# A change to a kernel

A Trainium2 kernel in raw Bass. Each change is traced through the code before it is run; then its result is given, and at the end why.

## The inputs

From the reference program:

~~~python
D_MODEL = 1024
BATCH = 1
SEQ = 256
DEPTH = 1
HEAD_DIM = 64
SB_HEADS = (D_MODEL // 2) // HEAD_DIM
DIFF_HEADS = (D_MODEL // 2) // (2 * HEAD_DIM)
SB_WIDTH = SB_HEADS * HEAD_DIM
DIFF_WIDTH = DIFF_HEADS * 2 * HEAD_DIM
MIX_WIDTH = SB_WIDTH + DIFF_WIDTH
IN_WIDTH = 3 * MIX_WIDTH
D_FF = -(-8 * D_MODEL // (3 * 256)) * 256
Q_BLOCK = 128
ROPE_THETA = 10000.0
NORM_EPS = 1e-6
SUBLN_EPS = 1e-5
DEPTH_2 = 2
N_Q_HEADS = 8
N_KV_HEADS = 2
Q_PER_KV = N_Q_HEADS // N_KV_HEADS
WINDOW = 128
ATTN_BLOCK = 128
ATTN_Q_WIDTH = N_Q_HEADS * HEAD_DIM
ATTN_KV_WIDTH = N_KV_HEADS * HEAD_DIM
N_RET_HEADS = 8
RET_KEY_DIM = 32
RET_VAL_DIM = 64
RET_CHUNK = 128
RET_QK_WIDTH = N_RET_HEADS * RET_KEY_DIM
RET_V_WIDTH = N_RET_HEADS * RET_VAL_DIM
D_FF_DENSE = 2816
N_EXPERTS = 8
TOP_K = 2
D_FF_EXPERT = 1408
N_DENSE_LAYERS = (DEPTH_2 + 1) // 2
N_MOE_LAYERS = DEPTH_2 // 2
IN_WIDTH_2 = sum(IN_SIZES)
DEEPNORM_ALPHA = (2 * DEPTH_2) ** 0.25
DEEPNORM_BETA = (8 * DEPTH_2) ** -0.25
def setup_inputs(seed=0):
    out = dict(first_inputs(seed))
    for name, value in second_inputs(seed + 1).items():
        if name != "x":
            out[name + "_2"] = value
    return out
def setup_inputs(seed=0):
    import zlib
    import numpy as np
    out = dict(_drawn_inputs(seed))
    spreads = {}
    factors = {'diff_q_norm_g': 4.317,
     'diff_k_norm_g': 5.42,
     'lambda_q1': 55.884,
     'lambda_k2': 2.822,
     'diff_subln_g': 4.792,
     'ffn_norm_g': 4.291,
     'ln_emb_g_2': 2.692,
     'ln_emb_b_2': 2.697,
     'b_gate_2': 52.355,
     'sink_logits_2': 61.75,
     'decay_fwd_2': 21.896,
     'decay_bwd_2': 22.016,
     'w_o_attn_2': 2.729,
     'router_b_2': 52.558}
    for name, (base, spread) in spreads.items():
        noise = np.random.default_rng([zlib.crc32(name.encode()), seed]).standard_normal(out[name].shape)
        drawn = base * np.exp(spread * noise) if base else spread * noise
        out[name] = jnp.asarray(drawn.astype(out[name].dtype))
    for name, factor in factors.items():
        out[name] = (out[name] * factor).astype(out[name].dtype)
    return out
~~~

## The kernel

This version passes the check below. Parts that the changes do not touch are left out, as marked.

~~~python
import math
from contextlib import ExitStack
import numpy as np
import concourse.bass as bass
from concourse import mybir
F32 = mybir.dt.float32
F32R = mybir.dt.float32r
U32 = mybir.dt.uint32
ALU = mybir.AluOpType
ACT = mybir.ActivationFunctionType
AX = mybir.AxisListType
P = 128
T = 256
TT = T // P
D = 1024
KT = D // P
# ... lines 17 to 26 left out
LOOP = PAIRS_DENSE - TAIL
# ... lines 28 to 45 left out
RAW_MOE = 2 * RING
# ... lines 47 to 110 left out
def two_blocks(nc, A, const_dram, out):
    with ExitStack() as ctx:
        def sb(name, shape, dt=F32):
            return ctx.enter_context(nc.sbuf_tensor(name, shape, dt))
        def sem(name):
            return ctx.enter_context(nc.semaphore(name))
# ... lines 117 to 124 stand in the diff
        h_lo_t = sb("h_lo_t", [P, 2, T], F32R)
        zeros = sb("zeros", [P, 512], F32R)
        x = sb("x", [P, TT, D])
        gb = sb("gb", [P, 2, D])
        const = sb("const", list(CONST_TABLE.shape))
        small = sb("small", [P, 768])
        scr_at = nc.sbuf_base + (-nc.sbuf_base) % 32
        scr = sb("scr", [P, 16896])
        ps = ctx.enter_context(nc.psum_tensor("ps", [P, 8, 512], F32))
# ... lines 134 to 154 left out
        normed = area(14848, TT, D)
        d_a, d_e = [s_a, area(3072, 4, 384)], [s_b, area(14848, 4, 384)]
        silu_t, hid = area(4096, 2, T), area(4608, 2, T)
# ... lines 158 to 161 left out
        flat = lambda v: v[:, :, :].rearrange("p k t -> p (k t)")
        wd_hi = [None, flat(mt_hi), over("wd_hi2", scr_at, 6144, UNIT)[:, :], over("wd_hi3", scr_at, 10240, UNIT)[:, :]]
        wd_lo = [None, flat(mt_lo), over("wd_lo2", scr_at, 8192, UNIT)[:, :], over("wd_lo3", scr_at, 12288, UNIT)[:, :]]
        wo_hi, wo_lo = over("wo_hi", scr_at, 5888, UNIT)[:, :], over("wo_lo", scr_at, 7936, UNIT)[:, :]
        raw_moe = [raw[:, (U_MOE + k) % RING, :] for k in range(RING)] + [area(at, UNIT) for at in (0, 2048, 4096)]
        wh_moe = [w_hi[:, (U_MOE + k) % RING, :] for k in range(RING)] + [flat(mt_hi)]
        wl_moe = [w_lo[:, (U_MOE + k) % RING, :] for k in range(RING)] + [flat(mt_lo)]
        xg_hi = [over("xg_hi0", scr_at, 6144, 1024), over("xg_hi1", scr_at, 7168, 1024)]
        xg_lo = [over("xg_lo0", scr_at, 8192, 1024), over("xg_lo1", scr_at, 9216, 1024)]
        h_hi_m = over("h_hi_m", scr_at, 10240, FT * P)
        h_lo_m = over("h_lo_m", scr_at, 10240 + FT * P, FT * P)
        y_hi = over("y_hi", scr_at, 10240 + 2 * FT * P, 1024)
        y_lo = over("y_lo", scr_at, 11264 + 2 * FT * P, 1024)
# ... lines 175 to 181 stand in the diff
        spill_told = area(16384, TT, SPILLS, 2)
        spill_of = area(16400, TT, 3, SPILLS, EXPERTS)
        spill_qty = area(16544, TT, 3, SPILLS)
        spill_in = area(16576, TT, 3, EXPERTS)
        spill_on = area(16640, SPILLS, EXPERTS)
        spill_tmp = area(16664, 3, EXPERTS)
# ... lines 188 to 200 left out
        y_mix = area(9984, 2, TT, D)
        merged = area(0, TT, D)
# ... lines 203 to 226 left out
        slot_of = sb("slot_of", [P, 2 * PASSES])[:, :].rearrange("p (e c) -> p e c", c=2)
        spill = sb("spill", [P, 2 * SPILLS], mybir.dt.int32)
        idx_u = sb("idx_u", [P, TT, 8], U32)
        slot_token = sb("slot_token", [P, PASSES], U32)
        x_dram = nc.dram_tensor("x_dram", (T, D), F32, kind="Internal").ap()
        rw_hi = sb("rw_hi", [P, KT * 8], F32R)
        rw_lo = sb("rw_lo", [P, KT * 8], F32R)
        rw_raw = sb("rw_raw", [P, KT * 8])
        rb = tiny(184, 8)
        logit_t = sb("logit_t", [EXPERTS, T])
        spare = tiny(764, 1)
        raw_landed = [sem(f"raw_landed{i}") for i in range(RING)]
        raw_moe_landed = [raw_landed[(U_MOE + k) % RING] for k in range(RING)] + [sem(f"raw_moe_landed{i}") for i in range(RING)]
        hi_ready, lo_ready, unit_used = sem("hi_ready"), sem("lo_ready"), sem("unit_used")
# ... lines 241 to 246 stand in the diff
        x_turned, xg_hi_ready, xg_ready = sem("x_turned"), sem("xg_hi_ready"), sem("xg_ready")
        y_hi_ready, y_ready, pick_ready = sem("y_hi_ready"), sem("y_ready"), sem("pick_ready")
        act_step, dve_step, pool_step = sem("act_step"), sem("dve_step"), sem("pool_step")
        x_landed = [sem(f"x_landed{t}") for t in range(TT)]
        consts_landed, small1_landed = sem("consts_landed"), sem("small1_landed")
        gb_landed, gb_used = sem("gb_landed"), sem("gb_used")
        var_ready, rstd_ready = sem("var_ready"), sem("rstd_ready")
        rows_ready, rows_turned, xt_hi_ready, xt_ready = sem("rows_ready"), sem("rows_turned"), sem("xt_hi_ready"), sem("xt_ready")
        zeroed = sem("zeroed")
        stored = sem("stored")
        S = {}
        def ev(name):
            if name not in S:
                S[name] = sem(name)
            return S[name]
        block = ctx.enter_context(nc.Block())
        class Chain:
            def __init__(self, engine, step):
                self.engine, self.step, self.n = engine, step, 0
            def __call__(self, ins):
                self.n += 1
                ins.then_inc(self.step, 1)
                self.engine.wait_ge(self.step, self.n)
        def wait_evacuated(eng, q):
# ... lines 271 to 276 stand in the diff
        def _(sp):
            sp.dma_start(x[:, 0, :], A["x"][0, 0:P, :]).then_inc(x_landed[0], 16)
            sp.dma_start(ident, const_dram[:, 0:P]).then_inc(ev("ident_landed"), 16)
            sp.dma_start(x[:, 1, :], A["x"][0, P:T, :]).then_inc(x_landed[1], 16)
            first = k_major(A["w_in"][0])[:, :, IN1[0][1]:IN1[0][1] + 256]
            whole = raw[:, 0, :].rearrange("p (k n) -> p k n", k=KT)
# ... lines 283 to 289 left out
            def fill(place, landed, first, second, width):
                for half, src in ((0, first), (1, second)):
                    dst = place[:, half * width:(half + 1) * width]
                    if len(src.shape) == 3:
                        dst = dst.rearrange("p (k n) -> p k n", k=src.shape[1])
                    elif len(src.shape) == 4:
                        dst = dst.rearrange("p (e k n) -> p e k n", e=src.shape[1], k=src.shape[2])
                    sp.dma_start(dst, src).then_inc(landed, 16)
# ... lines 298 to 329 left out
            def load_moe(m, e):
# ... lines 331 to 345 left out
                dst = raw_moe[m % RAW_MOE][:, 0:rows * width].rearrange("p (k n) -> p k n", n=width)
                sp.dma_start(dst[:, 0:2], v[:, 0:2]).then_inc(raw_moe_landed[m % RAW_MOE], 16)
                sp.dma_start(dst[:, 2:], v[:, 2:]).then_inc(raw_moe_landed[m % RAW_MOE], 16)
# ... lines 349 to 372 left out
        def _(pool):
# ... lines 374 to 379 left out
            def load_norm(n):
                if n:
                    pool.wait_ge(gb_used, n)
                for i, v in enumerate(norms[n]):
                    if v is not None:
                        pool.dma_start(gb[:, i, :], row(v, D)).then_inc(gb_landed, 16)
# ... lines 386 to 389 left out
            pool.wait_ge(unit_used, 2)
# ... lines 391 to 470 left out
        def _(act):
            link = Chain(act, act_step)
            A_ = nc.scalar.activation
            def split_hi(u, slot, count):
                act.wait_ge(raw_landed[slot], count * 32)
                if not (isinstance(u, int) and u < RING):
                    act.wait_ge(unit_used, u - RING + 1)
                A_(w_hi[:, slot, :], raw[:, slot, :], ACT.Copy).then_inc(hi_ready, 1)
            def split_to(u, dst, used):
                act.wait_ge(raw_landed[u % RING], (u // RING + 1) * 32)
                act.wait_ge(unit_used, used)
                A_(dst, raw[:, u % RING, :], ACT.Copy).then_inc(hi_ready, 1)
# ... lines 483 to 485 left out
            def evac(u, q, dst, src, func=ACT.Copy):
                act.wait_ge(unit_used, u + 1)
                A_(dst, src, func).then_inc(evacuated[q % 2], 1)
            def fetch_table(func):
                A_(spare, table("ones")[:, 0:1], func)
            def take_turned(n, t, half):
                act.wait_ge(rows_turned, 4 * n + 2 * t + half + 1)
                A_(xt_hi[:, 4 * half:4 * half + 4, t * P:(t + 1) * P],
                   ps[:, 2 + 2 * t + half, :].rearrange("p (k s) -> p k s", k=4), ACT.Copy).then_inc(xt_hi_ready, 1)
# ... lines 495 to 505 left out
            def first_norm():
# ... lines 507 to 511 left out
                A_(w_hi[:, 0, 0:1024], raw[:, 0, 0:1024], ACT.Copy).then_inc(ev("first_hi"), 1)
# ... lines 513 to 517 left out
                A_(w_hi[:, 0, 1024:2048], raw[:, 0, 1024:2048], ACT.Copy).then_inc(hi_ready, 1)
                take_turned(0, 1, 0)
                take_turned(0, 1, 1)
            def root(n, src, dst):
                act.wait_ge(ev("group_var"), n + 1)
                A_(dst, src, ACT.Sqrt).then_inc(ev("group_root"), 1)
# ... lines 524 to 526 left out
            def unit1(n):
# ... lines 528 to 531 left out
                dst = {"q": qT[:, 2 * second:2 * second + 2, :], "k": kT[:, 2 * second:2 * second + 2, :],
# ... lines 533 to 548 left out
            def sb_pv(g):
                act.wait_ge(ev("sb_pv"), g + 1)
                A_(mt_hi[:, 2 * g:2 * g + 2, :], ps[:, 6 + g, :].rearrange("p (k t) -> p k t", k=2), ACT.Copy).then_inc(ev("sb_mt_hi"), 1)
# ... lines 552 to 558 left out
            def d_t(_):
                for i in range(2):
                    act.wait_ge(ev("d_turned"), i + 1)
                    A_(dqkT[i], ps[:, 2 + 2 * i:4 + 2 * i, :].rearrange("p b (k t) -> p (b k) t", k=2), ACT.Copy).then_inc(ev("d_copied"), 1)
# ... lines 563 to 570 left out
            def d_x(g):
                act.wait_ge(ev("d_probs_turned"), g + 1)
                A_(s_c[:, 2:4, :], ps[:, 6:8, 0:384], ACT.Copy).then_inc(ev("d_probsT"), 1)
            def d_norm(_):
                for b in range(2):
                    act.wait_ge(ev("d_out_turned"), b + 1)
                    A_(mt_hi[:, 4 + 2 * b:6 + 2 * b, :], ps[:, 2 + b, :].rearrange("p (k t) -> p k t", k=2), ACT.Copy).then_inc(ev("d_mt_hi"), 1)
            def wo(n):
                act.wait_ge(unit_used, U_WO + n + 1)
# ... lines 580 to 582 left out
                act.wait_ge(ev("lam_sums"), 1)
                A_(lam2, lam2, ACT.Exp).then_inc(ev("lam_exp"), 1)
            tasks = {"unit": unit1, "sb_z": sb_z, "sb_cum": sb_cum, "sb_pv": sb_pv, "rot": rot, "d_t": d_t, "d_s": d_s,
                     "d_p": lambda g: None, "d_x": d_x, "d_pv": lambda g: None, "d_rows": lambda _: root(2, ss[:, 0:8], rs[:, 0:8]),
                     "d_norm": d_norm, "wo_half": lambda n: None, "wo": wo}
            for name, n in ORDER1:
# ... lines 589 to 598 stand in the diff
                split_hi(u + 2 + RING, (s0[0] + 2) % RING, count[2])
            def counts(u0, extra):
                return [(u0 + j + RING) // RING + 1 + extra for j in range(3)]
            def ffn(u0, q0, h0):
                with act.Fori(0, LOOP) as i:
                    ffn_pair(u0 + i * 3, (u0, q0), h0 + i * 2, [i + c for c in counts(u0, 0)])
# ... lines 605 to 612 stand in the diff
                    if i + 1 < TAIL:
                        split_to(ut + 3 * i + 5, wd_hi[i + 1], ut)
                fetch_table(ACT.Sqrt)
                split_to(ut + 3 * TAIL + 2, w_hi[:, (u0 + 2) % RING, :], ut + 2 * TAIL + 1)
            norm(1)
            ffn(U_FFN1, Q_FFN1, H_FFN1)
            norm(2, fetch=False)
            def mixer(l):
                U, Q = U_MIX[l], Q_MIX[l]
                def evac_wide(n, tiles=range(TT)):
                    done = [evacuated[(Q + n - 1 + t) % 2] for t in range(TT)]
                    for t in tiles:
                        if t:
                            act.wait_ge(unit_used, U + n + 1)
# ... lines 627 to 629 left out
                        if n == 8:
                            A_(vr[:, t, :], src, ACT.Copy).then_inc(done[t], 1)
                        else:
                            A_(sg[:, n // 10, t, :], src, ACT.Silu).then_inc(done[t], 1)
                def unit(n):
                    src = ps[:, (Q + n) % 2, :]
                    two = src.rearrange("p (t c) -> p t c", t=2)
                    if n == 0:
                        evac_wide(1, [0])
                        act.wait_ge(unit_used, U + 1)
# ... lines 640 to 643 left out
                    else:
                        act.wait_ge(unit_used, U + n + 1)
                    done = evacuated[(Q + n) % 2]
                    if n in (2, 3):
                        A_(qaT[:, 2 * n - 4:2 * n - 2, :], two, ACT.Copy).then_inc(done, 1)
                    elif n == 4:
# ... lines 650 to 652 left out
                        A_(va, src[:, T:2 * T].rearrange("p (t c) -> p t c", t=2), ACT.Copy).then_inc(done, 1)
                    elif n == 5:
                        A_(qrT, two, ACT.Copy).then_inc(done, 1)
                    elif n == 6:
                        A_(krT, two, ACT.Copy, scale=32 ** -0.5).then_inc(done, 1)
# ... lines 658 to 683 left out
                def gqa_t(g):
                    act.wait_ge(ev("g_turned"), 2 * l + g + 1)
                    A_(g_t, ps[:, 2:6, :].rearrange("p h (k t) -> p h k t", k=2), ACT.Copy).then_inc(ev("g_probsT"), 1)
                def gqa_out(_):
                    for b in range(2):
                        act.wait_ge(ev("attn_turned"), 2 * l + b + 1)
                        A_(mt_hi[:, 2 * b:2 * b + 2, :], ps[:, 2 + b, :].rearrange("p (k t) -> p k t", k=2), ACT.Copy).then_inc(ev("attn_hi"), 1)
# ... lines 691 to 693 left out
                def ret_t(b):
                    act.wait_ge(ev("ret_turned"), 2 * l + b + 1)
                    A_(mt_hi[:, 4 + 2 * b:6 + 2 * b, :], ps[:, 2 + b, :].rearrange("p (k t) -> p k t", k=2), ACT.Copy).then_inc(ev("ret_hi"), 1)
                def merge(c):
                    for b in (2 * c, 2 * c + 1):
                        act.wait_ge(ev("merged_turned"), 4 * l + b + 1)
                        A_(xt_hi[:, 2 * b:2 * b + 2, :], ps[:, 2 + b, :].rearrange("p (k t) -> p k t", k=2), ACT.Copy).then_inc(ev("merged_hi"), 1)
# ... lines 701 to 728 left out
            A_(rw_hi[:, :], rw_raw[:, :], ACT.Copy).then_inc(ev("router_hi"), 1)
# ... lines 730 to 732 left out
            A_(logit_t[:, :], ps[0:EXPERTS, 2, 0:T], ACT.Copy).then_inc(ev("logit_t"), 1)
            act.wait_ge(ev("top_diff"), 1)
            A_(tw[:, :, 0:1], tw[:, :, 0:1], ACT.Exp).then_inc(ev("top_exp"), 1)
            def split_moe(m):
# ... lines 737 to 741 left out
                act.wait_ge(unit_used, U_MOE + m - W_MOE + 1 if m >= W_MOE else U_MIX[1] + 23)
                A_(wh_moe[s][:, 0:width], raw_moe[k][:, 0:width], ACT.Copy).then_inc(hi_ready, 1)
            def take_rows(e, half, bank):
                act.wait_ge(x_turned, 2 * e + half + 1)
                A_(xg_hi[e % 2][:, half * 512:half * 512 + 512], ps[:, bank, :], ACT.Copy).then_inc(xg_hi_ready, 1)
            def expert(e):
                m, u = PER_EXPERT * e, U_MOE + PER_EXPERT * e
                more = e + 1 < PASSES
                def silu(c):
                    act.wait_ge(unit_used, u + 4 * c + 2)
                    n = CHUNKS[c][1]
                    A_(silu_m[:, 0:n], ps[:, 0, 0:n], ACT.Silu).then_inc(silued, 1)
                def take_hidden(c):
                    act.wait_ge(hid_turned, 3 * e + c + 1)
                    first, n = DOWN_TILES[c]
                    A_(h_hi_m[:, first * P:(first + n) * P], ps[:, 0 if c == 2 else 2, 0:n * P], ACT.Copy).then_inc(hid_hi_m, 1)
                def take_y(c):
                    act.wait_ge(unit_used, u + 17 + c)
                    A_(y_hi[:, c * 512:c * 512 + 512], ps[:, 3 - 2 * c, :], ACT.Copy).then_inc(y_hi_ready, 1)
# ... lines 761 to 813 left out
        def _(dve):
            link = Chain(dve, dve_step)
            TTo, TS, STT, CP = nc.vector.tensor_tensor, nc.vector.tensor_scalar, nc.vector.scalar_tensor_tensor, nc.vector.tensor_copy
            def split_lo(u, slot):
                dve.wait_ge(hi_ready, u + 1)
                TTo(w_lo[:, slot, :], raw[:, slot, :], w_hi[:, slot, :].bitcast(F32), ALU.subtract).then_inc(lo_ready, 1)
# ... lines 820 to 825 left out
            def low_of(dst_lo, dst_hi, bank, wait_for, count, done):
                dve.wait_ge(wait_for, count)
                TTo(dst_lo, ps[:, bank, :].rearrange("p (k t) -> p k t", k=2), dst_hi.bitcast(F32), ALU.subtract).then_inc(done, 1)
            def part_stats(t, c):
                return nc.vector.bn_stats(stats[:, t, c, :], x[:, t, c * 512:(c + 1) * 512])
            def norm(n, rms=False, turned=True, ready=None, begun=0, early=(), after=()):
# ... lines 832 to 836 left out
                def head(t):
                    link(nc.vector.bn_aggr(mv[:, t, :], stats[:, t, :, :]))
                    if rms:
                        link(TTo(ms[:, t:t + 1], mv[:, t, 0:1], mv[:, t, 0:1], ALU.mult))
                        TS(ms[:, t:t + 1], ms[:, t:t + 1], mv[:, t, 1:2], RMS_EPS, ALU.add, ALU.add).then_inc(var_ready, 1)
                    else:
                        TS(ms[:, t:t + 1], mv[:, t, 1:2], LN_EPS, None, ALU.add).then_inc(var_ready, 1)
                def tail(t):
                    dve.wait_ge(rstd_ready, 2 * n + t + 1)
                    link(nc.vector.reciprocal(rstd[:, t:t + 1], rstd[:, t:t + 1]))
                    for c in (slice(0, 512), slice(512, D)):
                        if rms:
                            STT(normed[:, t, c], x[:, t, c], rstd[:, t:t + 1], gb[:, 0, c], ALU.mult, ALU.mult).then_inc(rows_ready, 1)
                        else:
                            link(STT(x[:, t, c], x[:, t, c], mv[:, t, 0:1], gb[:, 0, c], ALU.subtract, ALU.mult))
                            STT(x[:, t, c], x[:, t, c], rstd[:, t:t + 1], gb[:, 1, c], ALU.mult, ALU.add).then_inc(rows_ready, 1)
                def low(t, half):
                    if turned:
                        dve.wait_ge(xt_hi_ready, 4 * n + 2 * t + half + 1)
                        k, s = slice(4 * half, 4 * half + 4), slice(t * P, (t + 1) * P)
                        TTo(xt_lo[:, k, s], ps[:, 2 + 2 * t + half, :].rearrange("p (k s) -> p k s", k=4),
                            xt_hi[:, k, s].bitcast(F32), ALU.subtract).then_inc(xt_ready, 1)
# ... lines 859 to 882 left out
            def group_rstd(n, eps, width, groups):
                TS(ss[:, 0:groups], ss[:, 0:groups], 1.0 / width, eps, ALU.mult, ALU.add).then_inc(ev("group_var"), 1)
# ... lines 885 to 888 left out
            def take_low(t, half):
                dve.wait_ge(xt_hi_ready, 2 * t + half + 1)
                k, s = slice(4 * half, 4 * half + 4), slice(t * P, (t + 1) * P)
                TTo(xt_lo[:, k, s], ps[:, 2 + 2 * t + half, :].rearrange("p (k s) -> p k s", k=4),
                    xt_hi[:, k, s].bitcast(F32), ALU.subtract).then_inc(xt_ready, 1)
            def first_norm():
# ... lines 895 to 899 left out
                TS(ms[:, 0:1], ms[:, 0:1], mv[:, 0, 1:2], RMS_EPS, ALU.add, ALU.add).then_inc(var_ready, 1)
                dve.wait_ge(gb_landed, 16)
                dve.wait_ge(x_landed[1], 16)
                for t in range(TT):
                    if t:
                        dve.wait_ge(ev("second_squared"), 1)
                        TS(ms[:, 1:2], ss[:, 0:1], 1.0 / D, RMS_EPS, ALU.mult, ALU.add).then_inc(var_ready, 1)
# ... lines 907 to 912 left out
                TTo(w_lo[:, 0, 0:1024], raw[:, 0, 0:1024], w_hi[:, 0, 0:1024].bitcast(F32), ALU.subtract).then_inc(ev("first_lo"), 1)
# ... lines 914 to 919 left out
                TTo(w_lo[:, 0, 1024:2048], raw[:, 0, 1024:2048], w_hi[:, 0, 1024:2048].bitcast(F32), ALU.subtract).then_inc(lo_ready, 1)
# ... lines 921 to 925 left out
            def mixing_weights():
                dve.wait_ge(small1_landed, 16 * 7)
                link(TTo(lam4[:, 0:3:2, :], lam4[:, 0:3:2, :], lam4[:, 1:4:2, :], ALU.mult))
                nc.vector.tensor_reduce(lam2, lam4[:, 0:3:2, :], AX.X, ALU.add).then_inc(ev("lam_sums"), 1)
# ... lines 930 to 953 left out
            def sb_cum(g):
                dve.wait_ge(ev("sb_acc"), g + 1)
                TTo(s_a, ps[:, 2:6, 0:384], s_a, ALU.add).then_inc(ev("sb_sum"), 1)
# ... lines 957 to 960 left out
            def rot(i):
# ... lines 962 to 970 left out
                TTo(v, v, rt, ALU.add).then_inc(ev("rotated"), 1)
# ... lines 972 to 1003 left out
            def d_rows(_):
# ... lines 1005 to 1007 left out
                link(nc.vector.tensor_reduce(ss[:, 0:8].rearrange("p (t h) -> p t h", t=TT), sq, AX.X, ALU.add))
# ... lines 1009 to 1017 left out
            def add_unit(u, q, n, alpha):
                dve.wait_ge(unit_used, u + 1)
                v = x[:, :, n * 256:(n + 1) * 256]
                STT(v, v, alpha, ps[:, q % 2, :].rearrange("p (t c) -> p t c", t=2), ALU.mult, ALU.add).then_inc(evacuated[q % 2], 1)
# ... lines 1022 to 1030 left out
                     "wo_half": lambda n: None,
                     "wo": lambda n: add_unit(U_WO + n, 12 + n, n, 1.0)}
            for name, n in ORDER1:
                if (name, n) == ("sb_z", 0):
                    dve.wait_ge(consts_landed, 16)
                if (name, n) == ("rot", 0):
# ... lines 1037 to 1048 stand in the diff
                split_lo(u + 2 + RING, (s0[0] + 2) % RING)
            def add_acc(n, alpha):
                def part(t, c):
                    if (t, c) == (1, 1):
                        dve.wait_ge(unit_used, U_MIX[n])
                    else:
                        dve.wait_ge(acc_done, 3 * n + 2 * t + c + 1)
                    v = x[:, t, c * 512:(c + 1) * 512]
                    link(STT(v, v, alpha, ps[:, 2 + 2 * t + c, :], ALU.mult, ALU.add))
                return part
            def ffn(u0, q0, h0):
                with dve.Fori(0, LOOP) as i:
                    ffn_pair(u0 + i * 3, (u0, q0), h0 + i * 2)
                ut, ht = u0 + 3 * LOOP, h0 + 2 * LOOP
# ... lines 1063 to 1070 stand in the diff
                    if i + 1 < TAIL:
                        split_lo_to(ut + 3 * i + 5, wd_hi[i + 1], wd_lo[i + 1])
            norm(1, rms=True, begun=1, after=[U_FFN1 + 2])
            ffn(U_FFN1, Q_FFN1, H_FFN1)
            norm(2, ready=add_acc(0, 1.0), after=[U_MIX[0] + 2])
            def mixer(l):
                U, Q = U_MIX[l], Q_MIX[l]
                def unit(n):
                    if n in (12, 14, 16, 18):
                        c = (n - 12) // 2
                        dve.wait_ge(ev("b_row"), 16 * (4 * l + c + 1))
                        for t in range(TT):
                            if t:
                                dve.wait_ge(unit_used, U + n + 1)
                            else:
                                dve.wait_ge(ev("first_rows"), 7 * l + PAIRS.index(n - 1) + 1)
                            bank = (Q + n - 1 + t) % 2
                            TTo(gates[:, t, c * 512:(c + 1) * 512], ps[:, bank, :], b_row, ALU.add).then_inc(evacuated[bank], 1)
                    split_next(U + n)
                def log_decay(_):
                    dve.wait_ge(ev("lg_exp"), l + 1)
                    TS(lg_t[:, 2, :], lg_t[:, 1, :], 1.0, None, ALU.add).then_inc(ev("lg_one"), 1)
                    dve.wait_ge(ev("lg_ln"), l + 1)
                    link(TS(ss[:, 0:16], lg_t[:, 2, :], -1.0, -1.0, ALU.add, ALU.mult))
                    link(TTo(ss[:, 0:16], lg_t[:, 1, :], ss[:, 0:16], ALU.add))
                    link(nc.vector.reciprocal(rs[:, 0:16], lg_t[:, 2, :]))
                    link(TTo(ss[:, 0:16], ss[:, 0:16], rs[:, 0:16], ALU.mult))
                    link(TTo(lg, lg, ss[:, 0:16], ALU.add))
# ... lines 1099 to 1153 left out
                def ret_var(b):
                    dve.wait_ge(ev("ret_squared"), 2 * l + b + 1)
                    link(nc.vector.tensor_reduce(ss[:, 0:16].rearrange("p (w h) -> p w h", h=4), y_sq[b], AX.X, ALU.add))
                    TS(ss[:, 0:16], ss[:, 0:16], 1.0 / 64, LN_EPS, ALU.mult, ALU.add).then_inc(ev("group_var"), 1)
                def ret_norm(b):
# ... lines 1159 to 1164 left out
                    TTo(sg[:, 0, :, c], sg[:, 0, :, c], sg[:, 1, :, c], ALU.add).then_inc(ev("ret_rows"), 1)
# ... lines 1166 to 1169 left out
                def ya_out(n):
                    q, c = Q + 19 + n, slice(n * 512, n * 512 + 512)
                    dve.wait_ge(unit_used, U + 19 + n + 1)
                    dve.wait_ge(ev("gate_ready"), 2 * l + 1)
                    TTo(y_mix[:, 0, :, c], product_banks(n), gates[:, :, c], ALU.mult).then_inc(evacuated[q % 2], 1)
                def yr(n):
                    q, c = Q + 21 + n, slice(n * 512, n * 512 + 512)
                    dve.wait_ge(unit_used, U + 21 + n + 1)
                    dve.wait_ge(ev("gate_ready"), 2 * l + 2)
                    TTo(y_mix[:, 1, :, c], product_banks(n), gates[:, :, D + n * 512:D + n * 512 + 512], ALU.mult).then_inc(evacuated[q % 2], 1)
                    wait_evacuated(dve, q - 2)
                    wait_evacuated(dve, q)
                    TTo(merged[:, :, c], y_mix[:, 0, :, c], y_mix[:, 1, :, c], ALU.add).then_inc(ev("merged_rows"), 1)
# ... lines 1183 to 1185 left out
                def add_out(t, c):
                    q = Q + 23 + 2 * t + c
                    if t:
                        dve.wait_ge(unit_used, U + 26 + c)
# ... lines 1190 to 1192 left out
                    STT(v, v, ALPHA, ps[:, q % 2, :], ALU.mult, ALU.add).then_inc(evacuated[q % 2], 1)
# ... lines 1194 to 1212 left out
            dve.wait_ge(xt_ready, 4 * 6)
# ... lines 1214 to 1236 left out
            TTo(sel8[:, 0, :, :], sel8[:, 0, :, :], sel8[:, 1, :, :], ALU.add).then_inc(ev("selected"), 1)
# ... lines 1238 to 1258 left out
            def take_rows(e, half, bank):
                dve.wait_ge(xg_hi_ready, 2 * e + half + 1)
                v = slice(half * 512, half * 512 + 512)
                TTo(xg_lo[e % 2][:, v], ps[:, bank, :], xg_hi[e % 2][:, v].bitcast(F32), ALU.subtract).then_inc(xg_ready, 1)
# ... lines 1263 to 1266 left out
            def expert(e):
                m, u = PER_EXPERT * e, U_MOE + PER_EXPERT * e
                more = e + 1 < PASSES
                def gate_up(c):
                    dve.wait_ge(unit_used, u + 4 * c + 4)
# ... lines 1272 to 1326 left out
            def add_moe(e, c):
                done = 2 * (e - EXPERTS + 1) + c + 1
                dve.wait_ge(ev("scattered"), done)
                for t in range(TT):
                    v = x[:, t, c * 512:(c + 1) * 512]
                    last = STT(v, v, ALPHA if e < EXPERTS else 1.0, ps[:, 4 + 2 * t + c, :], ALU.mult, ALU.add)
# ... lines 1333 to 1352 left out
        def _(pe):
            MM, TR = nc.tensor.matmul, nc.tensor.transpose
            def product(dst, a_hi, a_lo, b_hi, b_lo, start, stop):
                MM(dst, a_hi, b_hi, start=start, stop=False)
                MM(dst, a_hi, b_lo, start=False, stop=False)
                return MM(dst, a_lo, b_hi, start=False, stop=stop)
            def weights_still(s, col, dst, xh=xt_hi, xl=xt_lo, step=256, fresh=None):
                for k in range(KT):
                    if fresh is not None and k % 4 == 0:
                        pe.wait_ge(xt_ready, 4 * fresh + 3 + k // 4 if fresh else 2 + k // 2)
                    if fresh == 0 and k == 4:
                        pe.wait_ge(lo_ready, 1)
# ... lines 1365 to 1370 stand in the diff
                    tok = slice(t * P, (t + 1) * P)
                    last = product(dst, xh[:, k0 + k, tok], xl[:, k0 + k, tok], w_hi[:, s, w], w_lo[:, s, w], start and k == 0, stop and k == nk - 1)
                return last
            def begin(u, q):
                pe.wait_ge(lo_ready, u + 1)
                if q >= 2:
# ... lines 1377 to 1395 left out
            def unit1(n):
# ... lines 1397 to 1401 left out
                for c in range(2):
                    dst = ps[:, n % 2, c * 256:(c + 1) * 256]
                    last = weights_still(s, c * P, dst, fresh=0 if n == 0 else None) if IN1[n][0] in "qk" else tokens_still(s, c, dst)
                last.then_inc(unit_used, 1)
# ... lines 1406 to 1479 left out
            def wo_half(n):
# ... lines 1481 to 1484 left out
                MM(ps[:, (12 + n) % 2, :], zeros[:, 0:P], zeros[:, :], start=True, stop=False)
                for t in range(TT):
                    for k in range(KT // 2):
                        w = slice(k * 256, k * 256 + 256)
                        tok, s = slice(t * P, (t + 1) * P), (U_WO + n) % RING
                        product(ps[:, (12 + n) % 2, t * 256:(t + 1) * 256], mt_hi[:, k, tok], mt_lo[:, k, tok],
                                w_hi[:, s, w], w_lo[:, s, w], False, False)
            def wo(n):
# ... lines 1493 to 1496 left out
                for t in range(TT):
                    for k in range(KT // 2 if n < 2 else 0, KT):
                        w = slice(k * 256, k * 256 + 256)
                        tok, s = slice(t * P, (t + 1) * P), u % RING
                        last = product(ps[:, (12 + n) % 2, t * 256:(t + 1) * 256], mt_hi[:, k, tok], mt_lo[:, k, tok],
                                       w_hi[:, s, w], w_lo[:, s, w], n >= 2 and k == 0, n >= 2 and k == KT - 1)
                if n < 2:
                    last = MM(ps[:, (12 + n) % 2, :], zeros[:, 0:P], zeros[:, :], start=False, stop=True)
                last.then_inc(unit_used, 1)
            tasks = {"unit": unit1, "sb_z": sb_z, "sb_cum": sb_cum, "sb_pv": sb_pv, "rot": lambda n: None, "d_t": d_t,
                     "d_s": d_s, "d_p": lambda n: None, "d_x": d_x, "d_pv": d_pv, "d_rows": lambda n: None, "d_norm": d_norm,
                     "wo_half": wo_half, "wo": wo}
            for name, n in ORDER1:
                tasks[name](n)
            def ffn_pair(u, s0, half_q, fresh=None):
                for j in range(2):
# ... lines 1513 to 1523 stand in the diff
                    tok = slice(t * P, (t + 1) * P)
                    for c in range(2):
                        w = slice(j * 1024 + c * 512, j * 1024 + (c + 1) * 512)
                        last = product(ps[:, 2 + 2 * t + c, :], h_hi_t[:, j, tok], h_lo_t[:, j, tok], w_hi[:, s, w], w_lo[:, s, w],
                                       fresh is not None and j == 0, False)
                    return last
                for j in range(2):
                    pe.wait_ge(evacuated[(s0[1] + j) % 2], half_q[j] + 1)
                    for t in range(TT):
                        last = down(j, t)
                last.then_inc(unit_used, 1)
            def ffn(u0, q0, fresh):
                ffn_pair(u0, (u0, q0), [(q0 + j) // 2 for j in range(2)], fresh)
                with pe.Fori(1, LOOP) as i:
                    ffn_pair(u0 + i * 3, (u0, q0), [i + (q0 + j) // 2 for j in range(2)])
                ut, norm = u0 + 3 * LOOP, fresh + 1
                def gate_up(i, j):
# ... lines 1541 to 1548 stand in the diff
                    pe.wait_ge(lo_ready, ut + 3 * i + 3)
                    tok = slice(t * P, (t + 1) * P)
                    for j in range(2):
                        pe.wait_ge(evacuated[(q0 + j) % 2], LOOP + i + 1 + (q0 + j) // 2)
                        w = slice(j * 1024 + c * 512, j * 1024 + (c + 1) * 512)
                        last = product(ps[:, 2 + 2 * t + c, :], h_tail_hi[i][:, j, tok], h_tail_lo[i][:, j, tok], hi[:, w], lo[:, w],
# ... lines 1555 to 1565 left out
                last.then_inc(unit_used, 1)
# ... lines 1567 to 1575 left out
                last.then_inc(unit_used, TAIL - 1)
# ... lines 1577 to 1579 left out
            def mixer(l):
                U, Q = U_MIX[l], Q_MIX[l]
# ... lines 1582 to 1588 left out
                def wide_unit(n, part):
# ... lines 1590 to 1593 left out
                    last.then_inc(unit_used, 1)
                def by_rows(n, fresh=None):
                    for t in range(TT):
                        if t and fresh is not None:
                            turn_rows(fresh, x, [1])
                        for part in range(2):
                            if fresh is not None:
                                pe.wait_ge(xt_ready, 4 * fresh + 2 * t + part + 1)
# ... lines 1602 to 1604 left out
                            if t:
                                last.then_inc(unit_used, 1)
                def unit(n):
# ... lines 1608 to 1624 left out
                    last.then_inc(unit_used, 1)
# ... lines 1626 to 1692 left out
                def half_product(n):
# ... lines 1694 to 1705 left out
                    last.then_inc(unit_used, 1)
# ... lines 1707 to 1715 left out
                def out(_):
# ... lines 1717 to 1734 left out
                    part(1, 1, True).then_inc(unit_used, 1)
                    part(2, 1, True).then_inc(unit_used, 1)
                    turn_half(3 + 2 * l, x, 0, 0)
                    part(0, 1, False).then_inc(unit_used, 1)
                    turn_half(3 + 2 * l, x, 0, 1)
                    part(3, 1, False).then_inc(unit_used, 1)
# ... lines 1741 to 1753 left out
            pe.wait_ge(xt_ready, 4 * 6)
# ... lines 1755 to 1769 left out
            MM(ps[:, 3, 16:24], ones, second, start=False, stop=True).then_inc(ev("ranked"), 1)
# ... lines 1771 to 1786 left out
            def scatter(e, c, stop=False):
                pe.wait_ge(y_ready, 2 * e + c + 1)
                pe.wait_ge(pick_ready, e + 1)
                for t in range(TT):
                    tok, v, dst = slice(t * P, (t + 1) * P), slice(c * 512, c * 512 + 512), ps[:, 4 + 2 * t + c, :]
# ... lines 1792 to 1794 left out
            def expert(e):
# ... lines 1796 to 1798 left out
                def rows(p):
                    kind, c, half = EXPERT_UNITS[p]
                    n, s = CHUNKS[c][1], (e * PER_EXPERT + p) % W_MOE
                    bank = 0 if kind == "G" else 1
# ... lines 1803 to 1818 left out
                    last.then_inc(unit_used, 1)
                def turn_hidden(c):
                    pe.wait_ge(hid_rows, 3 * e + c + 1)
                    first, n = DOWN_TILES[c]
                    bank = 0 if c == 2 else 2
# ... lines 1824 to 1830 left out
                def down(p):
# ... lines 1832 to 1843 left out
                    last.then_inc(unit_used, 1)
# ... lines 1845 to 1927 left out
~~~

## The check

Each version is built for the chip and then run in the instruction-level simulator with its race detector on. The run must end, and the outputs must be finite and agree with the reference within bounds. A version can fail by a data race, a semaphore race, a deadlock, NaN or inf, wrong values, a read of memory that it has not written, or a refusal by the build. The simulator fills memory that was never written with NaN and refuses most reads of bytes that still belong to an earlier tile.

## Change 1, to the kernel above

~~~diff
--- before.py
+++ after.py
@@ -117,8 +117,8 @@
         raw = sb("raw", [P, RING, UNIT])
         w_hi = sb("w_hi", [P, RING, UNIT], F32R)
         w_lo = sb("w_lo", [P, RING, UNIT], F32R)
-        xt_hi = sb("xt_hi", [P, KT, T], F32R)
-        xt_lo = sb("xt_lo", [P, KT, T], F32R)
+        xt = sb("xt", [P, KT, 2, T], F32R)
+        xt_hi, xt_lo = xt[:, :, 0, :], xt[:, :, 1, :]
         mt_hi = sb("mt_hi", [P, KT, T], F32R)
         mt_lo = sb("mt_lo", [P, KT, T], F32R)
         h_hi_t = sb("h_hi_t", [P, 2, T], F32R)
@@ -175,7 +175,7 @@
         silu_m = area(15872, 512)
         hid_m = const[:, 512:1024]
         pick_now = [h_hi_t[:, 0, :], h_lo_t[:, 0, :]]
-        x_rows = [flat(xt_hi)[:, 0:D].bitcast(F32), flat(xt_hi)[:, D:2 * D].bitcast(F32), flat(xt_lo)[:, 0:D].bitcast(F32)]
+        x_rows = [xt[:, 2 * i:2 * i + 2, :, :].rearrange("p k a t -> p (k a t)").bitcast(F32) for i in range(3)]
         pick = area(10240, TT, EXPERTS, P)
         told = area(12288, TT, EXPERTS, 2)
         spill_pick = area(15104, TT, SPILLS, P)
@@ -241,6 +241,8 @@
         evacuated = [sem("evacuated0"), sem("evacuated1")]
         silu_ready, hid_ready, hid_hi = sem("silu_ready"), sem("hid_ready"), sem("hid_hi")
         acc_done = sem("acc_done")
+        gate_done, gate_low, gate_summed = sem("gate_done"), sem("gate_low"), sem("gate_summed")
+        up_low, up_summed = sem("up_low"), sem("up_summed")
         silued, hid_rows, hid_turned = sem("silued"), sem("hid_rows"), sem("hid_turned")
         hid_hi_m, hid_pair = sem("hid_hi_m"), sem("hid_pair")
         x_stored, rows_gathered = [sem(f"x_stored{t}") for t in range(TT)], [sem(f"rows_gathered{i}") for i in range(3)]
@@ -271,6 +273,8 @@
             eng.wait_ge(evacuated[q % 2], q // 2 + 1)
         def rows_place(e):
             return (2, 1) if e == EXPERTS + 2 else (e % 2, e // 2 + 1)
+        def dense_banks(r):
+            return (ps[:, 6, :], ps[:, 7, :]) if r else (ps[:, 0, :], ps[:, 1, :])
         def k_major(w):
             return w.rearrange("(k p) n -> p k n", p=P)
         @block.sync
@@ -589,10 +593,17 @@
                 if (name, n) == ("rot", 0):
                     mixing_weights()
                 tasks[name](n)
+            def take_lows(h, j, r, used):
+                gate, up = dense_banks(r)
+                act.wait_ge(gate_done, h + 1)
+                A_(silu_t[:, j, :], gate[:, T:2 * T], ACT.Copy).then_inc(gate_low, 1)
+                act.wait_ge(gate_summed, h + 1)
+                A_(silu_t[:, j, :], silu_t[:, j, :], ACT.Silu).then_inc(silu_ready, 1)
+                act.wait_ge(unit_used, used)
+                A_(hid[:, j, :], up[:, T:2 * T], ACT.Copy).then_inc(up_low, 1)
             def ffn_pair(u, s0, h, count):
                 for j in range(2):
-                    act.wait_ge(unit_used, u + j + 1)
-                    A_(silu_t[:, j, :], ps[:, (s0[1] + j) % 2, 0:T], ACT.Silu).then_inc(silu_ready, 1)
+                    take_lows(h + j, j, (s0[1] + j) % 2, u + j + 1)
                     act.wait_ge(hid_ready, h + j + 1)
                     A_(h_hi_t[:, j, :], hid[:, j, :], ACT.Copy).then_inc(hid_hi, 1)
                     split_hi(u + j + RING, (s0[0] + j) % RING, count[j])
@@ -605,8 +616,7 @@
                 ut, ht = u0 + 3 * LOOP, h0 + 2 * LOOP
                 for i in range(TAIL):
                     for j in range(2):
-                        act.wait_ge(unit_used, ut + 2 * i + j + 1)
-                        A_(silu_t[:, j, :], ps[:, (q0 + j) % 2, 0:T], ACT.Silu).then_inc(silu_ready, 1)
+                        take_lows(ht + 2 * i + j, j, (q0 + j) % 2, ut + 2 * i + j + 1)
                         act.wait_ge(hid_ready, ht + 2 * i + j + 1)
                         A_(h_tail_hi[i][:, j, :], hid[:, j, :], ACT.Copy).then_inc(hid_hi, 1)
                         split_to(ut + 3 * i + 3 + j, w_hi[:, (u0 + j) % RING, :], ut + 2 * i + j + 1)
@@ -1037,12 +1047,19 @@
                     mixing_weights()
                 tasks[name](n)
             residual_whole(Q_FFN1)
+            def take_sums(r, j, h):
+                gate, up = dense_banks(r)
+                dve.wait_ge(gate_low, h + j + 1)
+                TTo(silu_t[:, j, :], gate[:, 0:T], silu_t[:, j, :], ALU.add).then_inc(gate_summed, 1)
+                dve.wait_ge(up_low, h + j + 1)
+                TTo(hid[:, j, :], up[:, 0:T], hid[:, j, :], ALU.add).then_inc(up_summed, 1)
+                dve.wait_ge(up_summed, h + j + 1)
             def ffn_pair(u, s0, h):
                 for j in range(2):
                     bank = (s0[1] + j) % 2
+                    take_sums(bank, j, h)
                     dve.wait_ge(silu_ready, h + j + 1)
-                    up = ps[:, bank, T:2 * T]
-                    TTo(hid[:, j, :], up, silu_t[:, j, :], ALU.mult).then_inc(hid_ready, 1)
+                    TTo(hid[:, j, :], hid[:, j, :], silu_t[:, j, :], ALU.mult).then_inc(hid_ready, 1)
                     dve.wait_ge(hid_hi, h + j + 1)
                     TTo(h_lo_t[:, j, :], hid[:, j, :], h_hi_t[:, j, :].bitcast(F32), ALU.subtract).then_inc(evacuated[bank], 1)
                     split_lo(u + j + RING, (s0[0] + j) % RING)
@@ -1063,8 +1080,9 @@
                 for i in range(TAIL):
                     for j in range(2):
                         bank = (q0 + j) % 2
+                        take_sums(bank, j, ht + 2 * i)
                         dve.wait_ge(silu_ready, ht + 2 * i + j + 1)
-                        TTo(hid[:, j, :], ps[:, bank, T:2 * T], silu_t[:, j, :], ALU.mult).then_inc(hid_ready, 1)
+                        TTo(hid[:, j, :], hid[:, j, :], silu_t[:, j, :], ALU.mult).then_inc(hid_ready, 1)
                         dve.wait_ge(hid_hi, ht + 2 * i + j + 1)
                         TTo(h_tail_lo[i][:, j, :], hid[:, j, :], h_tail_hi[i][:, j, :].bitcast(F32), ALU.subtract).then_inc(evacuated[bank], 1)
                         split_lo(ut + 3 * i + 3 + j, (u0 + j) % RING)
@@ -1365,6 +1383,17 @@
                     w = slice(k * step + col, k * step + col + P)
                     last = product(dst, w_hi[:, s, w], w_lo[:, s, w], xh[:, k, :], xl[:, k, :], k == 0, k == KT - 1)
                 return last
+            def both_still(s, col, dst, fresh=None):
+                for k in range(KT):
+                    if fresh is not None and k % 4 == 0:
+                        pe.wait_ge(xt_ready, 4 * fresh + 3 + k // 4)
+                    w = slice(col + k * P, col + (k + 1) * P)
+                    if k == 0:
+                        MM(dst, w_hi[:, s, w], xt[:, k, :, :].rearrange("p a t -> p (a t)"), start=True, stop=False)
+                    last = MM(dst[:, 0:T], w_lo[:, s, w], xt_hi[:, k, :], start=False, stop=False)
+                    if k:
+                        last = MM(dst, w_hi[:, s, w], xt[:, k, :, :].rearrange("p a t -> p (a t)"), start=False, stop=k == KT - 1)
+                return last
             def tokens_still(s, t, dst, xh=xt_hi, xl=xt_lo, k0=0, nk=KT, step=256, col=0, width=256, start=True, stop=True):
                 for k in range(nk):
                     w = slice(k * step + col, k * step + col + width)
@@ -1513,11 +1542,9 @@
                     s, bank = (s0[0] + j) % RING, (s0[1] + j) % 2
                     pe.wait_ge(lo_ready, u + j + 1)
                     pe.wait_ge(evacuated[bank], half_q[j])
-                    weights_still(s, 0, ps[:, bank, 0:T], step=P, fresh=fresh if j == 0 else None)
-                    for k in range(KT):
-                        w = slice(1024 + k * P, 1024 + (k + 1) * P)
-                        last = product(ps[:, bank, T:2 * T], w_hi[:, s, w], w_lo[:, s, w], xt_hi[:, k, :], xt_lo[:, k, :], k == 0, k == KT - 1)
-                    last.then_inc(unit_used, 1)
+                    gate, up = dense_banks(bank)
+                    both_still(s, 0, gate, fresh=fresh if j == 0 else None).then_inc(gate_done, 1)
+                    both_still(s, 1024, up).then_inc(unit_used, 1)
                 s = (s0[0] + 2) % RING
                 pe.wait_ge(lo_ready, u + 3)
                 def down(j, t):
@@ -1541,8 +1568,9 @@
                     s, bank = (u0 + j) % RING, (q0 + j) % 2
                     pe.wait_ge(lo_ready, ut + 3 * i + j + 1)
                     pe.wait_ge(evacuated[bank], LOOP + i + (q0 + j) // 2)
-                    weights_still(s, 0, ps[:, bank, 0:T], step=P)
-                    weights_still(s, 1024, ps[:, bank, T:2 * T], step=P).then_inc(unit_used, 1)
+                    gate, up = dense_banks(bank)
+                    both_still(s, 0, gate).then_inc(gate_done, 1)
+                    both_still(s, 1024, up).then_inc(unit_used, 1)
                 def down(i, t, c):
                     hi = wd_hi[i] if i else w_hi[:, (u0 + 2) % RING, :]
                     lo = wd_lo[i] if i else w_lo[:, (u0 + 2) % RING, :]
~~~

### Trace

1. Hunks in the diff's order.
 - `xt_hi` and `xt_lo` become views of one tensor `xt` [P, KT, 2, T] (F32R).
 - `x_rows` becomes three views `xt[:, 2*i:2*i+2, :, :]`.
 - Five new semaphores: `gate_done`, `gate_low`, `gate_summed`, `up_low`, `up_summed`.
 - `dense_banks(r)` gives banks 0,1 for r = 0 and 6,7 for r = 1.
 - ScalarE: `take_lows` in `ffn_pair` and in the tail (`silu_t`, `hid`).
 - VectorE: `take_sums` in both; the multiply now reads `hid` instead of PSUM.
 - TensorE: new `both_still`; `ffn_pair` and `gate_up` use it into two banks.

2. Layout. The old pair held 2 x 8 x 256 floats per partition, and `xt` holds 8 x 2 x 256, so there is no growth. For fixed k, the a step is 256 elements and the t step is 1, so `"p a t -> p (a t)"` is one run of 512. That equals the 512 moving limit and one 2 KiB bank of fp32 output. `xt_hi[:, k, tok]` stays a unit-step run. ScalarE's destination `xt_hi[:, 4*half:4*half+4, ...]` is [P, 4, 128] with k step 512 and stays inside its row. Does anything still flatten the strided view? The only printed user of `flat(xt_hi)` was `x_rows`, which is rewritten. Left-out lines cannot be judged.

3. `x_rows`: each view covers 2 x 2 x 256 = 1024 floats, and i = 2 ends at k = 5 of 8, so it is in bounds and the three are disjoint. They now overlap both hi and lo parts, where `x_rows[0]` was hi only. Could a gather land on a low part still being read? Gathered rows are indexed by `slot_token`, which comes from the ranking, which comes from the logits. `A_(logit_t[:, :], ps[0:EXPERTS, 2, 0:T], ...)` reads finished router products, and those products, whose lines are left out, are the last reads of `xt_hi` and `xt_lo`. The gather code itself is left out, but its data dependence puts it after both halves are read.

4. Arithmetic of `both_still`.
 - k = 0: `MM(dst, w_hi, [x_hi|x_lo], start=True)` overwrites all 512 columns. Then w_lo·x_hi is added on columns 0:256.
 - k = 1..6: w_lo·x_hi goes into 0:256, then w_hi·[x_hi|x_lo] into 0:512.
 - k = 7: the wide matmul is last and has `stop=True`.

 Does a start clear a live group? Gate and up have separate banks and each has one start, which by the Trainium skill's PSUM page clears the whole bank's bits and then sets the written columns. Low-half plus high-half gives hi·hi + lo·hi + hi·lo, the three products of `product`. Weight columns are `col + k*128`, with col 0 and 1024, the same as the removed `step=P` and `1024 + k * P`. The returned matmul is the last one, so `gate_done` and `unit_used` follow completed work.

5. Fresh wait: `4 * fresh + 3 + k // 4`. At fresh = 1, k = 0 waits for 7, which means increments (t0,h0), (t0,h1), (t1,h0). That covers k 0..3 for all 256 tokens. k = 4 waits for 8. VectorE's low subtract waits on `xt_hi_ready`, so this also covers the hi half, which the wide moving operand needs together with lo. The up call has no wait but comes after k = 4 of the gate call.

6. Banks on entry. For r = 0 the PE waits `evacuated[0]` but also writes bank 1, formerly the odd unit's. Is bank 1 free? Wo unit 3 (q = 15) is added into x by `add_unit` on VectorE. The norm's tile statistics need that x, and `xt_ready` 7 comes after them; the wait stands before the first matmul. Banks 6 and 7 served `sb_pv` and `d_x`, whose copies feed `mt_hi` and the differential products consumed by wo, hence also before the norm. After a mixer, bank readers such as `add_out` (1,1) likewise precede tile 1's `bn_aggr` and so `xt_ready` +3. The same norm wait protects them.

7. Banks inside the loop. Let r = (q0+j)%2. Pair i waits `evacuated[r]` at i + (q0+j)//2. That increment is on the VectorE subtract into `h_lo_t`, issued after `dve.wait_ge(hid_hi, ...)`. Before it, VectorE waited `gate_low` and `up_low` (ScalarE's two PSUM reads done) and `up_summed` (its own up read done). `hid_hi` implies the Silu, which waited `gate_summed`, so the gate read is done too. All four reads of the bank pair are covered. First trip i = 0, middle i = 5 and the tail's `LOOP + i + (q0+j)//2` follow one formula. Down accumulates in banks 2..5, disjoint from 0, 1, 6, 7.

8. Bank collisions within a unit. After `gate_done` ScalarE reads the gate bank while the PE writes the up bank: different banks. VectorE reads gate only after `gate_low`. ScalarE reads up after `unit_used`, while VectorE is past gate and waits for `up_low`. VectorE reads up after `up_low`. No two engines meet on one bank.

9. `silu_t` and `hid` chains. Write `silu_t` (copy), add, Silu in place, multiply: the waits are `gate_low`, `gate_summed`, `silu_ready`. The in-place Silu reads VectorE's finished result. `hid`: copy, `up_low`, add, `up_summed`, multiply in place, `hid_ready`, hi copy, `hid_hi`, subtract. The same-engine read after write on VectorE, add then multiply, has the explicit `dve.wait_ge(up_summed, h + j + 1)`.

10. WAR on `hid`. ScalarE now writes `hid[:, j, :]` while VectorE's subtract of the prior pair read it. ScalarE waits `unit_used` of the new unit, and the PE began that unit only after `evacuated[r]` from exactly that subtract, since j and r stay paired. For `silu_t`, ScalarE had already waited the prior `hid_ready`. At first use of the scratch region, `unit_used` follows the norm on VectorE, so earlier block readers are behind it as they were for `silu_t`.

11. Counts. ScalarE passes h + j and waits h + j + 1; VectorE passes h and waits h + j + 1; in the tail ht + 2i is used on both sides. With h0 = 0: j = 0 waits 1, j = 1 waits 2, i = 3 gives 7 and 8, and the tail starts at 2·LOOP + 1. `gate_done` grows once per (pair, j), like `silu_ready`. Each new semaphore has one incrementing engine, and the counts carry over with h0. No ambiguity.

12. Cycle? PE: gate, then up, with no wait on the new semaphores. ScalarE: gate copy, wait add, Silu, wait unit, up copy, wait `hid_ready`. VectorE: wait gate copy, add, wait up copy, add, wait Silu, multiply. Every wait names an earlier item of the other list. Splits into `w_hi` slots still follow the same `unit_used`, after both matmul sets.

13. Exit. The mixer's first units use banks 0 and 1 by parity, while bank 1's last FFN use was parity 0. The last downs wait both parities of `evacuated`, so bank 1 is clear.

14. Legality. ScalarE and VectorE read fp32 PSUM, with one PSUM input per VectorE instruction (`gate` with `silu_t`, `up` with `hid`). Outputs are SBUF fp32. Copy stands in every table set, so the added copies need no Silu reload. Five semaphores are added to a total that the printed lines do not fully show.

15. Weighing. No printed line yields a fault. The riskiest new access is parity 0's write to bank 1 and parity 1's to 6 and 7 under a single parity's semaphore. It closes on entry by the `xt_ready` wait in `both_still` and in the loop by `evacuated[bank]` on the final subtract. Residual risk lies in left-out users of `xt_hi`/`xt_lo`. The forecast is a pass.

Verdict before the run: it passes the check (chance of passing: 87 in 100).

### Result

The version passed the check. It also gave the right result on a Trainium2 chip.

## Why change 1 passed

A near version failed with a data race:

~~~text
RaceCondition: Single-core race (core 0)
READ(scr) without proper synchronization with prior op WRITE(scr) which is DVE instruction #156, but this READ is only synchronized with DVE instructions through #155.
Prior Instruction I-3551 : DVE TensorTensor wait:S[up_low]>=R[DVE_tmp_3546] out=[dt.float32@scr_set+4608:[[16896, 128], [1, 256]]] in=[dt.float32@ps_set+512:[[4096, 128], [1, 256]], dt.float32@scr_set+4608:[[16896, 128], [1, 256]]] op=AluOpType.add  update:S[dve_step]++1
[cut]
~~~

From that version to this one:

~~~diff
--- before.py
+++ after.py
@@ -242,5 +242,6 @@
         silu_ready, hid_ready, hid_hi = sem("silu_ready"), sem("hid_ready"), sem("hid_hi")
         acc_done = sem("acc_done")
-        gate_done, gate_low, gate_summed, up_low = sem("gate_done"), sem("gate_low"), sem("gate_summed"), sem("up_low")
+        gate_done, gate_low, gate_summed = sem("gate_done"), sem("gate_low"), sem("gate_summed")
+        up_low, up_summed = sem("up_low"), sem("up_summed")
         silued, hid_rows, hid_turned = sem("silued"), sem("hid_rows"), sem("hid_turned")
         hid_hi_m, hid_pair = sem("hid_hi_m"), sem("hid_pair")
@@ -1052,5 +1053,6 @@
                 TTo(silu_t[:, j, :], gate[:, 0:T], silu_t[:, j, :], ALU.add).then_inc(gate_summed, 1)
                 dve.wait_ge(up_low, h + j + 1)
-                link(TTo(hid[:, j, :], up[:, 0:T], hid[:, j, :], ALU.add))
+                TTo(hid[:, j, :], up[:, 0:T], hid[:, j, :], ALU.add).then_inc(up_summed, 1)
+                dve.wait_ge(up_summed, h + j + 1)
             def ffn_pair(u, s0, h):
                 for j in range(2):
~~~

The delicate spot is VectorE's own read after write on `hid`: the add writes `hid[:, j, :]`, and the multiply into the same bytes reads it. The Trainium skill's VectorE page says that the DRAIN does not make such a pair safe, so a semaphore wait is needed. The line that supplies it is `dve.wait_ge(up_summed, h + j + 1)`.

The near version used `link(...)`, which also increments and waits. But `Chain` counts in Python: `self.n += 1` runs once while the body of `with dve.Fori(0, LOOP) as i` is traced. The increment repeats each trip, while the wait keeps one constant. From the second trip `dve_step` already stands at or above that constant, so the wait passes without the new add.

The message fits. The prior op is the DVE add at `scr_set+4608`, which is `hid` for j = 0, reading `ps_set+512`, bank 1. It carries `update:S[dve_step]++1`, and its own wait is on a register, as in a loop. The read is synchronized only through #155, the write being #156. The reader is cut; likely it is the multiply.

In this version h is `h0 + i * 2`, so the `up_summed` target rises by 2 per trip, matching one increment per j.

The rule that a pair needs a wait comes from the skill page and the message; the stale constant comes from the code.

The trace in hindsight. Step 9 decided it: it names the add, the multiply and the explicit `up_summed` wait between them. Step 11 recounts correctly: in trip i = 3 with h0 = 0 the targets are 7 and 8, and the tail starts at 2·LOOP + 1. Neither step says why the target must follow the loop index, which is what the near version got wrong. Step 3 leaned on data dependence because the gather code is left out, and step 2 left unseen users of the views open. The pass finds no fault there in the simulator, and the given chip run was right too. The semaphore total, left open in step 14, did not stop the build.

To carry over. When a kernel change adds a dependent pair on one VectorE queue inside a `Fori` body, check that the wait between them has a target built from the loop index; a helper that counts in Python, like `Chain`, gives a constant that later trips meet too early.
